# Depthwise-convolution input kept in SBUF for the Vector engine's tiles, with the staged construction of the head-broadcast matrices on GpSimd

A Trainium2 kernel in raw Bass, reviewed for correctness before it was run.

## The reference

~~~python
import math
import jax, jax.numpy as jnp
from jax import lax
import numpy as np
D_MODEL = 1024
BATCH = 1
SEQ = 512
DEPTH = 2
CHUNK = 64
D_FF = 2816
FFN_RES = 0.5
D_CONV = D_MODEL // 2
CONV_A_WIDTH = 31
N_HEADS_B = 8
HEAD_DIM = 64
D_ATTN = N_HEADS_B * HEAD_DIM
Q_BLOCK = 128
CONV_C_WIDTH = 3
D_SHORT = D_MODEL
N_EVEN = (DEPTH + 1) // 2
N_ODD = DEPTH // 2
D_IN_EVEN = 2 * D_CONV + 3 * D_ATTN + N_HEADS_B
D_IN_ODD = 3 * D_SHORT
EPS = 1e-6
kernel_name = "hybrid_conformer_fox_shortconv_trunk"
def rmsnorm(x, g):
    xf = x.astype(jnp.float32)
    y = xf * lax.rsqrt(jnp.mean(xf * xf, axis=-1, keepdims=True) + EPS)
    return (y * g.astype(jnp.float32)).astype(x.dtype)
def swiglu(x, w_gate, w_up, w_down):
    return (jax.nn.silu(x @ w_gate) * (x @ w_up)) @ w_down
def causal_depthwise_conv(x, w):
    k_width = w.shape[0]
    return lax.conv_general_dilated(
        x, w[:, None, :].astype(x.dtype), window_strides=(1,),
        padding=[(k_width - 1, 0)],
        dimension_numbers=("NWC", "WIO", "NWC"),
        feature_group_count=x.shape[-1])
def forgetting_attention(q, k, v, log_f):
    b, s_len, h, dh = q.shape
    nb = s_len // Q_BLOCK
    scale = 1.0 / math.sqrt(dh)
    cum = jnp.cumsum(log_f, axis=1).transpose(0, 2, 1)
    qh = q.transpose(0, 2, 1, 3)
    kh = k.transpose(0, 2, 1, 3)
    vh = v.transpose(0, 2, 1, 3)
    q_blocks = qh.reshape(b, h, nb, Q_BLOCK, dh).transpose(2, 0, 1, 3, 4)
    f_blocks = cum.reshape(b, h, nb, Q_BLOCK).transpose(2, 0, 1, 3)
    q_pos = jnp.arange(s_len).reshape(nb, Q_BLOCK)
    k_pos = jnp.arange(s_len)
    def block(args):
        qi, fi, pi = args
        logits = jnp.einsum("bhqd,bhkd->bhqk", qi, kh,
                            preferred_element_type=jnp.float32) * scale
        logits = logits + fi[..., None] - cum[:, :, None, :]
        logits = jnp.where(k_pos[None, :] <= pi[:, None], logits, -jnp.inf)
        p = jax.nn.softmax(logits, axis=-1)
        return jnp.einsum("bhqk,bhkd->bhqd", p.astype(vh.dtype), vh)
    o = lax.map(block, (q_blocks, f_blocks, q_pos))
    return o.transpose(1, 0, 3, 2, 4).reshape(b, s_len, h * dh)
def even_mixer(h, w_in, b_f, conv_w, conv_b, conv_norm, q_norm, k_norm, w_out):
    b, s_len, _ = h.shape
    z = h @ w_in
    splits = np.cumsum([D_CONV, D_CONV, D_ATTN, D_ATTN, D_ATTN]).tolist()
    u, g, q, k, v, f_logit = jnp.split(z, splits, axis=-1)
    a = u * jax.nn.sigmoid(g)
    a = causal_depthwise_conv(a, conv_w) + conv_b
    a = jax.nn.silu(rmsnorm(a, conv_norm))
    q = rmsnorm(q.reshape(b, s_len, N_HEADS_B, HEAD_DIM), q_norm)
    k = rmsnorm(k.reshape(b, s_len, N_HEADS_B, HEAD_DIM), k_norm)
    v = v.reshape(b, s_len, N_HEADS_B, HEAD_DIM)
    log_f = jax.nn.log_sigmoid(f_logit.astype(jnp.float32) + b_f.astype(jnp.float32))
    o = forgetting_attention(q, k, v, log_f)
    return jnp.concatenate([a, o.astype(a.dtype)], axis=-1) @ w_out
def odd_mixer(h, w_in, conv_w, w_out):
    z = h @ w_in
    gate_b, gate_c, hh = jnp.split(z, 3, axis=-1)
    y = gate_b * causal_depthwise_conv(gate_c * hh, conv_w)
    return y @ w_out
def setup_inputs(seed: int = 0) -> dict:
    key = jax.random.key(seed)
    ks = iter(jax.random.split(key, 32))
    f32 = jnp.float32
    def nrm(shape, fan_in):
        return jax.random.normal(next(ks), shape, f32) * (fan_in ** -0.5)
    def gain(shape):
        return 1.0 + 0.02 * jax.random.normal(next(ks), shape, f32)
    return {
        "x": jax.random.normal(next(ks), (BATCH, SEQ, D_MODEL), f32),
        "ffn1_norm": gain((DEPTH, D_MODEL)),
        "ffn1_w_gate": nrm((DEPTH, D_MODEL, D_FF), D_MODEL),
        "ffn1_w_up": nrm((DEPTH, D_MODEL, D_FF), D_MODEL),
        "ffn1_w_down": nrm((DEPTH, D_FF, D_MODEL), D_FF),
        "mix_norm": gain((DEPTH, D_MODEL)),
        "ffn2_norm": gain((DEPTH, D_MODEL)),
        "ffn2_w_gate": nrm((DEPTH, D_MODEL, D_FF), D_MODEL),
        "ffn2_w_up": nrm((DEPTH, D_MODEL, D_FF), D_MODEL),
        "ffn2_w_down": nrm((DEPTH, D_FF, D_MODEL), D_FF),
        "ev_w_in": nrm((N_EVEN, D_MODEL, D_IN_EVEN), D_MODEL),
        "ev_b_f": jax.random.uniform(next(ks), (N_EVEN, N_HEADS_B), f32, 1.0, 5.0),
        "ev_conv_w": nrm((N_EVEN, CONV_A_WIDTH, D_CONV), CONV_A_WIDTH),
        "ev_conv_b": 0.01 * jax.random.normal(next(ks), (N_EVEN, D_CONV), f32),
        "ev_conv_norm": gain((N_EVEN, D_CONV)),
        "ev_q_norm": gain((N_EVEN, HEAD_DIM)),
        "ev_k_norm": gain((N_EVEN, HEAD_DIM)),
        "ev_w_out": nrm((N_EVEN, D_CONV + D_ATTN, D_MODEL), D_CONV + D_ATTN),
        "od_w_in": nrm((N_ODD, D_MODEL, D_IN_ODD), D_MODEL),
        "od_conv_w": nrm((N_ODD, CONV_C_WIDTH, D_SHORT), CONV_C_WIDTH),
        "od_w_out": nrm((N_ODD, D_SHORT, D_MODEL), D_SHORT),
    }
def reference(x, ffn1_norm, ffn1_w_gate, ffn1_w_up, ffn1_w_down, mix_norm,
              ffn2_norm, ffn2_w_gate, ffn2_w_up, ffn2_w_down,
              ev_w_in, ev_b_f, ev_conv_w, ev_conv_b, ev_conv_norm, ev_q_norm,
              ev_k_norm, ev_w_out, od_w_in, od_conv_w, od_w_out):
    for layer in range(DEPTH):
        x = x + FFN_RES * swiglu(rmsnorm(x, ffn1_norm[layer]), ffn1_w_gate[layer],
                                 ffn1_w_up[layer], ffn1_w_down[layer])
        h = rmsnorm(x, mix_norm[layer])
        if layer % 2 == 0:
            i = layer // 2
            x = x + even_mixer(h, ev_w_in[i], ev_b_f[i], ev_conv_w[i], ev_conv_b[i],
                               ev_conv_norm[i], ev_q_norm[i], ev_k_norm[i], ev_w_out[i])
        else:
            i = layer // 2
            x = x + odd_mixer(h, od_w_in[i], od_conv_w[i], od_w_out[i])
        x = x + FFN_RES * swiglu(rmsnorm(x, ffn2_norm[layer]), ffn2_w_gate[layer],
                                 ffn2_w_up[layer], ffn2_w_down[layer])
    return x
_drawn_inputs = setup_inputs
def setup_inputs(seed=0):
    import zlib
    import numpy as np
    out = dict(_drawn_inputs(seed))
    spreads = {}
    factors = {'ffn1_norm': 3.495,
     'ffn2_norm': 4.824,
     'ev_conv_b': 5.274,
     'ev_conv_norm': 4.657,
     'ev_q_norm': 8.0,
     'ev_k_norm': 8.0}
    for name, (base, spread) in spreads.items():
        noise = np.random.default_rng([zlib.crc32(name.encode()), seed]).standard_normal(out[name].shape)
        drawn = base * np.exp(spread * noise) if base else spread * noise
        out[name] = __import__('jax').numpy.asarray(drawn.astype(out[name].dtype))
    for name, factor in factors.items():
        out[name] = (out[name] * factor).astype(out[name].dtype)
    return out
~~~

## The kernel before

This version passed the check below.

Parts that the change does not touch are left out, as marked.

~~~python
import math
from contextlib import ExitStack
import concourse.bass as bass
from concourse import mybir
P = 128
BANKS = 8
EPS = 1e-6
MASKED = -1.0e30
class Phase:
    def __init__(self, kind, units, row_tiles, **more):
        self.kind, self.units, self.row_tiles = kind, units, row_tiles
        self.groups = units // 4
        self.norm = more.get("norm")
        self.next_norm = more.get("next_norm")
        self.gate = more.get("gate")
        self.source = more.get("source")
        self.weights = more.get("weights")
        self.factor = more.get("factor", 1.0)
        self.next = None
def plan(phases):
    unit = pair = gate_act = h = 0
    for n, ph in enumerate(phases):
# ... lines 23 to 33 left out
def trunk(nc, t_in, out):
    f32, f32r = mybir.dt.float32, mybir.dt.float32r
    ACT, ALU, AX = mybir.ActivationFunctionType, mybir.AluOpType, mybir.AxisListType
    x_in = t_in["x"]
    _, S, D = x_in.shape
    FF = t_in["ffn1_w_gate"].shape[2]
    CONV = t_in["ev_conv_w"].shape[2]
    TAPS = t_in["ev_conv_w"].shape[1]
    TAPS_C = t_in["od_conv_w"].shape[1]
    HEADS = t_in["ev_b_f"].shape[1]
    HD = t_in["ev_q_norm"].shape[1]
    ATT = HEADS * HD
    KD, KF, TB = D // P, FF // P, S // P
    CB, AB = CONV // P, ATT // P
    HALF = KF // 2
    QK = 2 * AB
# ... lines 50 to 71 left out
    A_GATE, VP, A_OUT = phases[2], phases[4], phases[5]
    LAST = phases[-1]
# ... lines 74 to 83 left out
    ROW = 4 * S
    SLOT = P * HALF
    x = own("x", [P, KD, S])
    XG = room(2 * KD * ROW)
    xg_hi, xg_lo = at("xg_hi", [P, KD, S], f32r, XG), at("xg_lo", [P, KD, S], f32r, XG + KD * ROW)
    H = room(2 * KF * ROW)
# ... lines 90 to 93 left out
    GATE, ACTED, SCALED, HID = room(2 * ROW), room(2 * ROW), room(ROW), room(ROW)
# ... lines 95 to 101 left out
    WIDE = 2 * P
    ident, ones = own("ident", [P, P]), own("ones", [P, P])
    ident_r, mask_r = own("ident_r", [P, P], f32r), own("mask_r", [P, P + WIDE], f32r)
    GAINS = 6 * KD
    GAIN_COL = [(n % 3 * 2 + n // 3) * KD for n in range(6)]
    FIRST = 2 * KD
    V_CB, V_CN, V_OD = GAINS, GAINS + CB, GAINS + 2 * CB
    V_Q = V_OD + TAPS_C * KD
    NVEC = V_Q + 2
# ... lines 111 to 127 left out
    VAT = H + 4 * AB * ROW
    v_hi, v_lo = at("v_hi", [P, TB, ATT], f32r, VAT), at("v_lo", [P, TB, ATT], f32r, VAT + TB * ATT * 4)
    wf_hi, wf_lo = at("wf_hi", [P, KD, P], f32r, VAT), at("wf_lo", [P, KD, P], f32r, VAT + KD * P * 4)
    CAT = VAT + 2 * TB * ATT * 4
# ... lines 132 to 134 left out
    AIN = CAT + 2 * KD * ROW
# ... lines 136 to 142 left out
    NORM_AT = H + (AB + 2) * ROW
# ... lines 144 to 151 left out
    NPROD = 4
# ... lines 153 to 157 left out
    HALF_ROWS = [TB, TB // 2]
    PT = [XG + 2 * sum(HALF_ROWS) * WIDE * 4 * par for par in range(2)]
# ... lines 160 to 163 left out
    NPR = 8
    PROBS_B = PT[1] + 2 * sum(HALF_ROWS) * WIDE * 4
# ... lines 166 to 174 left out
    DVE_TILES, ACT_TILES = [0, 2], [1, 3]
    TAPS_A, TAPS_QK = [0, 4, 3, 4, 4, 4, 4, 4], [2, 2, 4, 2, 4, 1, 4, 4]
    assert sum(TAPS_A) + sum(TAPS_QK[:2]) == TAPS
    TAPS_T = 1
    ACT_TAPS_A, ACT_TAPS_QK, ACT_TAPS_V, ACT_TAPS_T = [3, 3, 4, 3], [2, 3, 4, 4, 4, 4, 4, 4], [4, 4, 4], 2
    assert sum(ACT_TAPS_A) + sum(ACT_TAPS_QK) + sum(ACT_TAPS_V) + 4 * ACT_TAPS_T == TAPS * len(ACT_TILES)
    HEAD_ORDER = [half * AB + j for j in range(AB) for half in range(2)]
    CUM_AT = 6
    V_FANS = [(1, 2), (2, 1), (3, 1)]
    Q_ORDER = [TB - 1, TB - 2, 1, 0]
    TILES = HEADS * TB
    PAIRS = TILES // 2
    CHUNKS = PAIRS // 2
    INV_AT, TURN_AT, PT_AT, PV_AT, OUT_AT = 1, 2, 3, 5, 8
    STEPS = TB * (AB - 1) + OUT_AT + 2
    NEXT_SPLIT = (12, 14)
# ... lines 191 to 197 left out
    A_SQ, A_SUM = [4, 6, 8, 14], PAIRS
    assert sorted(Q_ORDER) == list(range(TB))
    MERGE_AT = (STEPS - 4, STEPS - 3)
    SILU_AT = [(0, 2), (0, 3), (1, 0), (1, 1)]
    SRC = {"h": (h_hi, h_lo), "y": (y_hi, y_lo)}
    def raws(ap):
        return ap.bitcast(f32)
    with ExitStack() as ctx:
        bank = [ctx.enter_context(nc.psum_tensor(f"bank{i}", [P, S], f32)) for i in range(BANKS)]
        def sem(name):
            return ctx.enter_context(nc.semaphore(name))
# ... lines 209 to 221 left out
        ssq_done, mean_ready, root_ready, rstd_ready = (
            sem("ssq_done"), sem("mean_ready"), sem("root_ready"), sem("rstd_ready"))
        gate_scaled, gate_acted, gate_ready, pair_out = (
            sem("gate_scaled"), sem("gate_acted"), sem("gate_ready"), sem("pair_out"))
        hhi_ready, hlo_ready = sem("hhi_ready"), sem("hlo_ready")
        step = sem("step")
        wf_cleared, wfhi_ready, wflo_ready, f_done = (
            sem("wf_cleared"), sem("wfhi_ready"), sem("wflo_ready"), sem("f_done"))
        col_done, col_ready = sem("col_done"), sem("col_ready")
        lf_abs, lf_exp, lf_log, cum_ready = (
            sem("lf_abs"), sem("lf_exp"), sem("lf_log"), sem("cum_ready"))
        cum_cleared, cumhi_ready, cumlo_ready = sem("cum_cleared"), sem("cumhi_ready"), sem("cumlo_ready")
        a_rstd, conv_moved, v_done = sem("a_rstd"), sem("conv_moved"), sem("v_done")
        inv_ready, probs_ready = sem("inv_ready"), sem("probs_ready")
        pt_cleared = sem("pt_cleared")
        fan_ready, rsel_ready, rsel_step = sem("fan_ready"), sem("rsel_ready"), sem("rsel_step")
        qk_out, qk_sq, qk_sum = sem("qk_out"), sem("qk_sq"), sem("qk_sum")
        qk_mean, qk_root, qk_rstd, qk_fanned = sem("qk_mean"), sem("qk_root"), sem("qk_rstd"), sem("qk_fanned")
        qk_scaled, qkhi_ready, qklo_ready = sem("qk_scaled"), sem("qkhi_ready"), sem("qklo_ready")
        vhi_ready, vlo_ready = sem("vhi_ready"), sem("vlo_ready")
        scores_done, max_ready, exp_done = sem("scores_done"), sem("max_ready"), sem("exp_done")
        probs_turned, pthi_ready, ptlo_ready, pv_done = (
            sem("probs_turned"), sem("pthi_ready"), sem("ptlo_ready"), sem("pv_done"))
        ohi_ready, olo_ready = sem("ohi_ready"), sem("olo_ready")
        conv_done, a_sq, a_added, a_sum = sem("conv_done"), sem("a_sq"), sem("a_added"), sem("a_sum")
# ... lines 247 to 261 left out
        def _(sp):
            def load(ph, g, u):
# ... lines 264 to 285 left out
                else:
                    sp.wait_ge(wlo_ready, g * 4 + (ph.unit0 + u - 3))
                sp.dma_start(unit_view(ph, raw, u), src).then_inc(w_arrived[u], 16)
            def load_vectors():
                for n, name in enumerate(("mix_norm", "ffn2_norm")):
# ... lines 291 to 308 left out
            QD = D // len(x_arrived)
# ... lines 310 to 330 left out
        def _(pool):
# ... lines 332 to 335 left out
            pool.affine_select(out=ident[:, :], in_=ident[:, :], compare_op=ALU.not_equal, fill=1.0, base=0,
                               pattern=[[-1, P]], channel_multiplier=1).then_inc(consts_ready, 1)
            pool.memset(head_sel[:, :, :], 0.0).then_inc(sel_ready, 1)
            pool.wait_ge(sel_ready, 1)
# ... lines 340 to 346 left out
            pool.affine_select(out=mask_r[:, P:2 * P], in_=raws(mask_r[:, P:2 * P]), compare_op=ALU.is_ge,
                               fill=MASKED, base=0, pattern=[[-1, P]], channel_multiplier=1).then_inc(sel_ready, 1)
            def add_squares(norm):
                if norm:
# ... lines 351 to 353 left out
                with pool.Fori(0, KD // 2) as g:
                    for half in range(2):
                        pool.wait_ge(sq_ready, g * 2 + (KD * norm + half + 1))
                        pool.tensor_tensor(sq_sum[:, :], sq_sum[:, :], sq[:, half, :], ALU.add)\
                            .then_inc(sq_added, 1)
                        pool.wait_ge(sq_added, g * 2 + (KD * norm + half + 1))
            pool_taps = [0]
            def add_taps(n):
                for m in range(pool_taps[0], min(pool_taps[0] + n, TAPS * len(ACT_TILES))):
                    b, shift = ACT_TILES[m // TAPS], m % TAPS
                    if shift == 0:
                        continue
                    p = m - m // TAPS - 1
                    pool.wait_ge(tap_made, m + 1)
                    if p:
                        pool.wait_ge(tap_added, p)
                    pool.tensor_tensor(conv[:, b, shift:S], conv[:, b, shift:S], tap_prod[:, p % NPROD, 0:S - shift],
                                       ALU.add).then_inc(tap_added, 1)
                pool_taps[0] += n
            def gates(ph):
                pool.wait_ge(rstd_ready, ph.norm + 1)
                n = ph.units // 2
                def one(f, par):
                    src = gate if ph.gate == "none" else acted
                    if ph.gate == "none":
                        pool.wait_ge(gate_scaled, f + (ph.pair0 + 1))
                    else:
                        pool.wait_ge(gate_acted, f + (ph.act0 + 1))
                    if not isinstance(f, int) or ph.pair0 + f > 0:
                        pool.wait_ge(pair_out, f + ph.pair0)
                    pool.tensor_tensor(scaled[:, :], src[:, par, :], rstd[:, :], ALU.mult).then_inc(gate_ready, 1)
                one(0, 0)
                one(1, 1)
# ... lines 387 to 395 left out
            for ph in phases:
# ... lines 397 to 399 left out
                    pool.wait_ge(unit_done, ph.unit0)
                    pool.memset(raws(wf_hi[:, :, :]), 0.0).then_inc(wf_cleared, 1)
                    pool.memset(raws(wf_lo[:, :, :]), 0.0).then_inc(wf_cleared, 1)
                if ph.kind == "pair":
                    gates(ph)
                if ph.kind == "single":
                    with pool.Fori(0, KD) as f:
                        pool.wait_ge(conv3_done, f + 1)
                        tile = c_out[:, bass.ds(f, 1), :]
                        pool.tensor_tensor(tile, tile, rstd[:, :].unsqueeze(1), ALU.mult).then_inc(y_gated, 1)
                if ph is A_GATE:
                    pool.wait_ge(pair_out, ph.pair0 + CB)
                    for n in range(2):
                        pool.memset(head_fan[n][:, :, :], 0.0).then_inc(fan_ready, 1)
                    pool.wait_ge(fan_ready, 2)
                    for n in range(2):
                        for half in range(2):
                            view = head_fan[n][:, half::2, :].rearrange("r j (a c) -> r j a c", a=2)
                            pool.affine_select(out=view, in_=view, compare_op=ALU.not_equal, fill=1.0,
                                               base=-2 * (half * AB + n * AB // 2),
                                               pattern=[[-2, AB // 2], [-1, 2], [0, HD]], channel_multiplier=1)\
                                .then_inc(fan_ready, 1)
                    pool.wait_ge(fan_ready, 6)
                    pool.wait_ge(rstd_ready, 2)
                    pool.wait_ge(gate_acted, ph.act0 + CB)
                    pool.memset(raws(row_sel[:, :, :]), 0.0).then_inc(rsel_step, 1)
                    for n, off in enumerate(range(0, P, 32)):
                        pool.wait_ge(rsel_step, n + 1)
                        done = rsel_ready if off == P - 32 else rsel_step
                        pool.affine_select(out=row_sel[:, :, :], in_=raws(row_sel[:, :, :]), compare_op=ALU.not_equal,
                                           fill=1.0, base=-off, pattern=[[-1, HEADS], [0, P]],
                                           channel_multiplier=1).then_inc(done, 1)
                    for n in range(QK):
                        add_taps(ACT_TAPS_QK[n])
                        if n == CUM_AT - 1:
                            pool.memset(raws(cum_r[:, :]), 0.0).then_inc(cum_cleared, 1)
                            pool.memset(raws(ncum_r[:, :]), 0.0).then_inc(cum_cleared, 1)
                if ph is VP:
                    add_taps(sum(ACT_TAPS_V))
                    pool.wait_ge(unit_done, ph.unit0 + ph.units)
                    for par in range(2):
                        for pt in (pt_hi[par], pt_lo[par]):
                            for c in range(2):
                                pool.memset(raws(pt[c][:, HALF_ROWS[c] - 1, 0:P]), 0.0).then_inc(pt_cleared, 1)
                    pool.wait_ge(ssq_done, 2)
                    for t in range(STEPS):
                        if 0 <= t - INV_AT < PAIRS:
# ... lines 447 to 453 left out
                        if t in A_SQ[1:]:
# ... lines 455 to 459 left out
                            pool.tensor_tensor(sq_sum[:, :], first, sq[:, b % 2, :], ALU.add).then_inc(a_added, 1)
                    pool.wait_ge(a_rstd, 1)
                    for b in range(CB):
                        pool.tensor_tensor(conv[:, b, :], conv[:, b, :], rstd[:, :], ALU.mult).then_inc(a_scaled, 1)
# ... lines 464 to 468 left out
        def _(act):
            act.dma_start(first_rows[:, :], t_in["ffn1_norm"].rearrange("l (k p) -> (l k) p", p=P))\
                .then_inc(first_arrived, 16)
            def split_hi(ph, g, u):
# ... lines 473 to 482 left out
                else:
                    act.wait_ge(w_arrived[u % 4], g * 16 + 16 * (i // 4 + 1))
                    act.wait_ge(unit_done, g * 4 + (i - 1))
                act.activation(w_hi[:, u % 2, 0:n], raw[:, u % 4, 0:n], ACT.Copy).then_inc(whi_ready, 1)
            def new_x(j, half, norm):
                act.wait_ge(x_new, j + (KD * norm + 1))
                if not isinstance(j, int) or KD * norm + j >= 2:
                    act.wait_ge(sq_added, j + (KD * norm - 1))
                one = bass.ds(j, 1)
                act.activation(xg_hi[:, one, :], x[:, one, :], ACT.Copy, scale=vec[:, bass.ds(j + GAIN_COL[norm], 1)])\
                    .then_inc(xhi_ready, 1)
                act.activation(sq[:, half:half + 1, :], x[:, one, :], ACT.Square).then_inc(sq_ready, 1)
            def norm_root(ready, n, mean, out_root, done):
                act.wait_ge(ready, n)
                act.activation(out_root, mean, ACT.Sqrt).then_inc(done, 1)
            def pair(ph):
                def group(g):
                    first = isinstance(g, int) and g == 0
                    for u in range(4):
# ... lines 502 to 506 left out
                        if ph is A_GATE and first and u == 3:
                            act.wait_ge(wf_arrived, 32)
                            act.wait_ge(wf_cleared, 2)
                            act.activation(wf_hi[:, :, 0:HEADS], wf_raw[:, :, :], ACT.Copy).then_inc(wfhi_ready, 1)
                        if first and u == 0:
                            norm_root(mean_ready, ph.norm + 1, mean_sq[:, :], root[:, :], root_ready)
                            split_hi(ph, g, 3)
                        if u % 2 == 0 and ph.gate != "none":
                            func = ACT.Silu if ph.gate == "silu" else ACT.Sigmoid
                            act.wait_ge(gate_scaled, f + (ph.pair0 + 1))
                            if not first:
                                act.wait_ge(gate_ready, f + (ph.pair0 - 1))
                            act.activation(acted[:, par, :], gate[:, par, :], func).then_inc(gate_acted, 1)
                        if ph is A_GATE and not first:
                            conv_taps(ACT_TAPS_A[u])
                        if u % 2 == 1 and ph.gate == "silu":
                            act.wait_ge(pair_out, f + (ph.pair0 + 1))
                            act.activation(h_hi[:, bass.ds(f, 1), :], hid[:, :], ACT.Copy).then_inc(hhi_ready, 1)
                run_groups(ph, group)
            def run_groups(ph, group):
# ... lines 527 to 558 left out
            def send(j, par):
# ... lines 560 to 567 left out
                act.activation(out_rows[:, par, :, :], bank[6 + par][:, :].rearrange("p (t c) -> p t c", t=TB),
                               ACT.Copy).then_inc(out_staged, 1)
                act.wait_ge(out_staged, j + 1)
                act.dma_start(out[0].rearrange("(t p) d -> p t d", p=P)[:, :, bass.ds(j * P, P)],
                              out_rows[:, par, :, :]).then_inc(out_sent[par], 16)
            act_taps = [0]
            def conv_taps(n):
                for m in range(act_taps[0], min(act_taps[0] + n, TAPS * len(ACT_TILES))):
                    b, shift = ACT_TILES[m // TAPS], m % TAPS
                    k = TAPS - 1 - shift
                    wk = conv_w[:, k * CB + b:k * CB + b + 1]
                    if shift == 0:
                        act.wait_ge(pair_out, A_GATE.pair0 + b + 1)
                        act.activation(conv[:, b, :], a_in[:, b, :], ACT.Identity, scale=wk,
                                       bias=vec[:, V_CB + b:V_CB + b + 1]).then_inc(tap_made, 1)
# ... lines 583 to 599 left out
            def conv_silu(b):
# ... lines 601 to 603 left out
                act.wait_ge(a_acted, b + 1)
                act.activation(cat_hi[:, b, :], a_act[b][:, :], ACT.Copy).then_inc(ahi_ready, 1)
            def attention(ph):
                for t in range(STEPS):
# ... lines 608 to 616 left out
                    if 0 <= t - PT_AT < PAIRS:
                        for i in (2 * (t - PT_AT), 2 * (t - PT_AT) + 1):
# ... lines 619 to 623 left out
                            act.activation(pt_hi[par][chunk % 2][:, 0:qb + 1, c0:c0 + P],
                                           bank[4 + par][:, 0:(qb + 1) * P].rearrange("p (k q) -> p k q", q=P),
                                           ACT.Copy).then_inc(pthi_ready, 1)
                    if t < PAIRS:
                        for i in (2 * t, 2 * t + 1):
# ... lines 629 to 638 left out
                    if t in A_SQ:
                        n = A_SQ.index(t)
                        if n < 2:
                            act.wait_ge(conv_done, 1)
                            act.wait_ge(tap_added, (TAPS - 1) * n)
                        elif n == 2:
                            act.wait_ge(tap_added, (TAPS - 1) * 2)
                        else:
                            act.wait_ge(conv_done, 2)
                        norm_squares((0, 1, 3, 2)[n], n)
                    if t == A_SUM + 1:
                        norm_root(am_ready, 1, a_mean[:, :], a_root[:, :], ar_ready)
            act.wait_ge(consts_ready, 3)
            act.activation(ident_r[:, :], ident[:, :], ACT.Copy).then_inc(identr_ready, 1)
            act.wait_ge(first_ready, 1)
            new_x(0, 0, 0)
# ... lines 655 to 660 left out
            for ph in phases:
# ... lines 662 to 667 left out
                elif ph.kind == "single":
                    for i in range(ph.units):
                        split_hi(ph, i // 4, i % 4 + 2)
                        act.wait_ge(y_out, i + 1)
                        act.activation(y_hi[:, i, :], hid[:, :], ACT.Copy).then_inc(yhi_ready, 1)
                elif ph.kind == "qk":
                    act.wait_ge(vec_ready, 2)
                    act.activation(qk_gain[:, 0:1], vec[:, V_Q:V_Q + 1], ACT.Copy, scale=1.0 / math.sqrt(HD))\
                        .then_inc(qgain_ready, 1)
                    act.activation(qk_gain[:, 1:2], vec[:, V_Q + 1:V_Q + 2], ACT.Copy).then_inc(qgain_ready, 1)
                    for i in range(ph.units):
                        if i == AB + 1:
                            norm_root(qk_mean, 1, h_mean[:, :], h_root[:, :], qk_root)
                        split_hi(ph, i // 4, i % 4 + 2)
                        act.wait_ge(qk_out, i + 1)
                        if i >= 4:
                            act.wait_ge(qk_sum, i - 3)
                        act.activation(qk_sq_at[i % 4], qk_raw[:, i, :], ACT.Square).then_inc(qk_sq, 1)
                        if i == 1:
                            act.wait_ge(conv_done, 1)
                            act.activation(bank[7][:, :], a_in[:, DVE_TILES[1], :], ACT.Copy).then_inc(conv_moved, 1)
                        if i == 1:
                            act.wait_ge(lf_abs, 1)
                            act.activation(lf[2][:, :], lf[1][:, :], ACT.Exp, scale=-1.0).then_inc(lf_exp, 1)
                            act.wait_ge(lf_exp, 1)
                            act.activation(lf[3][:, :], lf[2][:, :], ACT.Ln, bias=1.0).then_inc(lf_log, 1)
                        if i == CUM_AT:
                            act.wait_ge(cum_ready, 1)
                            act.wait_ge(cum_cleared, 2)
                            for r in range(0, P, HD):
                                act.activation(cum_r[r:r + HEADS, :], cum[:, :], ACT.Copy).then_inc(cumhi_ready, 1)
                                act.activation(ncum_r[r:r + HEADS, :], cum[:, :], ACT.Copy, scale=-1.0)\
                                    .then_inc(cumhi_ready, 1)
                        conv_taps(ACT_TAPS_QK[i])
                elif ph.kind == "v":
# ... lines 703 to 713 left out
                    qk_high(4)
                    act.wait_ge(col_ready, 1)
                    for tb in range(TB):
                        if tb < TB - 1:
                            act.wait_ge(v_done, tb + 1)
                        else:
                            act.wait_ge(unit_done, ph.unit0 + ph.units)
# ... lines 721 to 724 left out
        def _(dve):
# ... lines 726 to 745 left out
                    .then_inc(wlo_ready, 1)
            def xg_low(j, norm):
                dve.wait_ge(xhi_ready, j + (KD * norm + 1))
                one = bass.ds(j, 1)
                dve.scalar_tensor_tensor(xg_lo[:, one, :], x[:, one, :], vec[:, bass.ds(j + GAIN_COL[norm], 1)],
                                         raws(xg_hi[:, one, :]), ALU.mult, ALU.subtract).then_inc(xlo_ready, 1)
            def invert(mean, rough_, corr_, out_):
                link(dve.tensor_tensor(corr_, rough_, rough_, ALU.mult))
                link(dve.scalar_tensor_tensor(corr_, corr_, -0.5, mean, ALU.mult, ALU.mult))
                return dve.scalar_tensor_tensor(out_, corr_, 1.5, rough_, ALU.add, ALU.mult)
            tap_order = [(b, n) for b in DVE_TILES for n in range(TAPS)]
            taps, tap_step = [0], {}
            def conv_taps(n, late=False):
                for b, shift in tap_order[taps[0]:taps[0] + n]:
                    k = TAPS - 1 - shift
                    wk = conv_w[:, k * CB + b:k * CB + b + 1]
                    src = a_in[:, b, :] if late else bank[7][:, :]
                    if shift == 0:
                        if b == DVE_TILES[0]:
                            dve.wait_ge(pair_out, A_GATE.pair0 + b + 1)
                        else:
                            dve.wait_ge(conv_moved, 1)
                        op = dve.tensor_scalar(conv[:, b, :], src, wk, vec[:, V_CB + b:V_CB + b + 1],
                                               ALU.mult, ALU.add)
                    else:
                        dve.wait_ge(step, tap_step[b])
                        op = dve.scalar_tensor_tensor(conv[:, b, shift:S], src[:, 0:S - shift], wk,
                                                      conv[:, b, shift:S], ALU.mult, ALU.add)
                    if k == 0:
                        op.then_inc(conv_done, 1)
                    else:
                        links[0] += 1
                        op.then_inc(step, 1)
                        tap_step[b] = links[0]
                taps[0] += n
            def pair(ph):
                def group(g):
                    first = isinstance(g, int) and g == 0
                    for u in range(4):
# ... lines 785 to 807 left out
                        if u % 2 == 0:
                            dve.tensor_tensor(gate[:, half, :], bank[u][:, :], rstd[:, :], ALU.mult)\
                                .then_inc(gate_scaled, 1)
                            if ph is A_GATE:
                                conv_taps(TAPS_A[4 * g + u])
                            continue
                        dve.wait_ge(gate_ready, f + (ph.pair0 + 1))
                        if ph.gate == "silu":
                            dve.tensor_tensor(hid[:, :], bank[u][:, :], scaled[:, :], ALU.mult).then_inc(pair_out, 1)
                            dve.wait_ge(hhi_ready, f + (ph.h0 + 1))
                            one = bass.ds(f, 1)
                            dve.tensor_tensor(h_lo[:, one, :], hid[:, :].unsqueeze(1), raws(h_hi[:, one, :]),
                                              ALU.subtract).then_inc(hlo_ready, 1)
                        elif ph.gate == "sigmoid":
                            dst = bank[7][:, :] if f == DVE_TILES[0] else a_in[:, f, :]
                            dve.tensor_tensor(dst, bank[u][:, :], scaled[:, :], ALU.mult).then_inc(pair_out, 1)
                            conv_taps(TAPS_A[4 * g + u])
                        else:
                            c1, o1 = c_in[:, bass.ds(f, 1), :], c_out[:, bass.ds(f, 1), :]
                            dve.tensor_tensor(c1, bank[u][:, :].unsqueeze(1), scaled[:, :].unsqueeze(1), ALU.mult)\
                                .then_inc(pair_out, 1)
                            dve.wait_ge(pair_out, f + (ph.pair0 + 1))
                            for s in range(TAPS_C):
                                wk = vec[:, bass.ds(f + (V_OD + (TAPS_C - 1 - s) * KD), 1)]
                                if s == 0:
                                    op = dve.tensor_scalar(o1, c1, wk, None, ALU.mult)
                                else:
                                    o_, c_ = c_out[:, bass.ds(f, 1), s:S], c_in[:, bass.ds(f, 1), 0:S - s]
# ... lines 836 to 899 left out
            def conv_norm(t):
# ... lines 901 to 910 left out
                if t == A_SUM + 4:
                    link(dve.tensor_tensor(a_corr[:, :], a_rough[:, :], a_rough[:, :], ALU.mult))
                    link(dve.scalar_tensor_tensor(a_corr[:, :], a_corr[:, :], -0.5, a_mean[:, :], ALU.mult, ALU.mult))
                    dve.scalar_tensor_tensor(rstd[:, :], a_corr[:, :], 1.5, a_rough[:, :], ALU.add, ALU.mult)\
                        .then_inc(a_rstd, 1)
            def attention(ph):
                head_mean(2)
# ... lines 918 to 923 left out
                qk_low(3)
                dve.wait_ge(cumhi_ready, 2 * (P // HD))
                for r in range(32, P, HD):
                    dve.tensor_tensor(cum_r[r:r + HEADS, :], cum[:, :], raws(cum_r[0:HEADS, :]), ALU.subtract)\
# ... lines 928 to 936 left out
                for t in range(STEPS):
# ... lines 938 to 947 left out
                    for par in range(2):
                        j = every(t, OUT_AT + par, TB, AB)
                        if j is not None:
                            p0 = par * HD
                            dve.wait_ge(ohi_ready, 2 * j + par + 1)
                            dve.tensor_tensor(cat_lo[p0:p0 + HD, CB + j, :], bank[6 + par][p0:p0 + HD, :],
                                              raws(cat_hi[p0:p0 + HD, CB + j, :]), ALU.subtract).then_inc(olo_ready, 1)
                    if 0 <= t - PT_AT < PAIRS:
                        for i in (2 * (t - PT_AT), 2 * (t - PT_AT) + 1):
                            qb, par, c = tile_of(i)[1], i % 2, i // 4 % 2
                            dve.wait_ge(pthi_ready, i + 1)
                            dst = (slice(None), slice(0, qb + 1), slice(qb % 2 * P, (qb % 2 + 1) * P))
                            dve.tensor_tensor(pt_lo[par][c][dst],
                                              bank[4 + par][:, 0:(qb + 1) * P].rearrange("p (k q) -> p k q", q=P),
                                              raws(pt_hi[par][c][dst]), ALU.subtract).then_inc(ptlo_ready, 1)
                    if QK - 3 + t < QK:
                        qk_low(QK - 3 + t)
                    conv_taps(TAPS_T, late=True)
                    conv_norm(t)
                    if t in NEXT_SPLIT:
                        split_lo(ph, 0, 4 + NEXT_SPLIT.index(t))
            dve.wait_ge(first_turned, 1)
            dve.tensor_copy(vec[:, 0:FIRST], bank[7][:, 0:FIRST]).then_inc(first_ready, 1)
            for j in range(KD + 1):
                if j < KD:
                    dve.wait_ge(x_turned, j + 1)
                    dve.tensor_copy(x[:, j, :], bank[4 + j % 2][:, :]).then_inc(x_new, 1)
                if j == 2:
                    split_lo(phases[0], 0, 0)
                if j:
# ... lines 978 to 981 left out
            for ph in phases:
# ... lines 983 to 999 left out
                elif ph.kind == "qk":
                    dve.wait_ge(col_done, 1)
                    dve.tensor_copy(rstd_col[:, :].unsqueeze(2),
                                    bank[4][:, :].rearrange("p (t c) -> p t c", t=TB)[:, :, 0:1]).then_inc(col_ready, 1)
                    for i in range(ph.units):
                        if i == AB + 1:
# ... lines 1006 to 1029 left out
        def _(pe):
            def product(dst, a, b, start, stop):
                pe.matmul(dst, a[0], b[0], start=start, stop=False)
                pe.matmul(dst, a[0], b[1], start=False, stop=False)
# ... lines 1034 to 1036 left out
            def run_groups(ph, group):
# ... lines 1038 to 1040 left out
                if ph.groups > peeled:
                    with pe.Fori(peeled, ph.groups) as g:
                        group(g)
            def projection(ph, g, u, wait_x=False, before=None):
                if before is None:
                    pe.wait_ge(wlo_ready, g * 4 + (ph.unit0 + u + 1))
# ... lines 1047 to 1055 left out
            def pair(ph):
                def group(g):
                    first = isinstance(g, int) and g == 0
                    for u in range(4):
                        if not first:
                            pe.wait_ge((gate_scaled, pair_out)[u % 2], g * 2 + (ph.pair0 + u // 2 - 1))
                        projection(ph, g, u, wait_x=first and u == 0,
                                   before=turn_in if first and u == 0 and ph is phases[0] else None)
# ... lines 1064 to 1126 left out
            X_LAST = KD * 6
            def turn_out(j, half):
                pe.wait_ge(x_new, j + (X_LAST + 1))
                if not isinstance(j, int) or j >= 2:
# ... lines 1131 to 1152 left out
            def attention():
                def scores(t):
# ... lines 1155 to 1176 left out
                    for h, rows, dst in both:
                        pe.matmul(dst[:, c0:c0 + WIDE], ident_r[:, :], mask_r[:, P - m0:P - m0 + WIDE],
                                  start=False, stop=True).then_inc(scores_done, 1)
                def turn(t):
                    if t == 0:
# ... lines 1182 to 1206 left out
                for t in range(STEPS):
                    if t < PAIRS:
                        scores(t)
                    if t == A_SUM:
                        pe.wait_ge(exp_done, 2 * t)
                        pe.wait_ge(a_added, CB - 1)
                        pe.matmul(bank[3][:, :], ones[:, :], sq_sum[:, :], start=True, stop=True).then_inc(a_sum, 1)
                    if QK - 3 + t < QK:
                        fan(QK - 3 + t)
                    for par in range(2):
                        chunk = every(t, PV_AT + par, 2, CHUNKS)
                        if chunk is not None:
                            weigh(chunk, par)
                    if 0 <= t - TURN_AT < PAIRS:
                        turn(t - TURN_AT)
                    if t in MERGE_AT:
                        n = MERGE_AT.index(t)
                        pe.wait_ge(wlo_ready, A_OUT.unit0 + n + 1)
                        merge_part(A_OUT, 0, n, list(range(CB - 1)))
            def fan(n):
                if n == 0:
                    pe.wait_ge(fan_ready, 6)
                    pe.wait_ge(col_ready, 1)
                if n % AB == 0:
                    pe.wait_ge(qk_rstd, n // AB + 1)
                if n >= 2:
                    pe.wait_ge(qk_scaled, n - 1)
                pe.matmul(bank[(4 if n < AB else 6) + n % 2][:, :], head_fan[n // AB][:, n % AB, :], head_rstd[n // AB][:, :],
                          start=True, stop=True).then_inc(qk_fanned, 1)
            def head_sum(n):
                pe.wait_ge(qk_sq, n + 1)
                if n == AB:
                    pe.wait_ge(qk_mean, 1)
                pe.matmul(bank[6][0:2 * HEADS, :], head_sel[:, HEAD_ORDER[n], :], qk_sq_at[n % 4],
                          start=n % AB == 0, stop=n % AB == AB - 1).then_inc(qk_sum, 1)
# ... lines 1242 to 1244 left out
            for ph in phases:
# ... lines 1246 to 1251 left out
                elif ph.kind == "single":
                    for i in range(ph.units):
                        if i >= 4:
                            pe.wait_ge(y_out, i - 3)
                        else:
                            pe.wait_ge((gate_scaled, pair_out)[i % 2], ph.pair_end - 1 + i // 2)
                        projection(ph, i // 4, i % 4)
                elif ph.kind == "qk":
# ... lines 1260 to 1265 left out
                    for i in range(ph.units):
                        if i >= 4:
                            pe.wait_ge(qk_out, i - 3)
                        else:
                            pe.wait_ge((gate_scaled, pair_out)[i % 2], A_GATE.pair0 + CB - 1 + i // 2)
                        projection(ph, i // 4, i % 4)
                        if i >= 2:
# ... lines 1273 to 1276 left out
                elif ph.kind == "v":
                    for u in range(ph.units):
                        pe.wait_ge(wlo_ready, ph.unit0 + u + 1)
                        wh, wl = weights(ph, u)
                        for tb in range(TB):
# ... lines 1282 to 1290 left out
                            elif u == ph.units - 1:
                                last.then_inc(v_done, 1)
                            if (u, tb) in ((0, 0), (0, 1)):
                                head_sum(QK - 2 + tb)
                            elif (u, tb) in V_FANS:
                                fan(2 + V_FANS.index((u, tb)))
                    pe.wait_ge(cumlo_ready, 2 * (P // HD))
                    pe.wait_ge(rsel_ready, 1)
                    attention()
_INS = ["x", "ffn1_norm", "ffn1_w_gate", "ffn1_w_up", "ffn1_w_down", "mix_norm", "ffn2_norm", "ffn2_w_gate",
        "ffn2_w_up", "ffn2_w_down", "ev_w_in", "ev_b_f", "ev_conv_w", "ev_conv_b", "ev_conv_norm", "ev_q_norm",
        "ev_k_norm", "ev_w_out", "od_w_in", "od_conv_w", "od_w_out"]
def kernel(**inputs):
# ... lines 1304 to 1308 left out
    for name in _INS:
        a = np.ascontiguousarray(inputs[name])
        arrays[f"in_{name}"] = a
        t_in[name] = nc.dram_tensor(f"in_{name}", a.shape, mybir.dt.from_np(a.dtype), kind="ExternalInput").ap()
    out = nc.dram_tensor("out", inputs["x"].shape, mybir.dt.float32, kind="ExternalOutput").ap()
# ... lines 1314 to 1316 left out
~~~

## The change

The Vector engine's two convolution tiles used to be read from PSUM bank 7, except by tile 2's taps in attention (`late=True`): tile 0 was written there directly and tile 2 was copied there by ScalarE. This version writes every tile to `a_in` and reads it from SBUF, so the bank-7 copy, `conv_moved` and the `late` switch go away. Because `a_in[:, 0, :]` is now live until the first convolution ends, `head_fan[1]` is built later, after `conv_done` reaches 1. TensorE therefore waits for each of the two fan matrices separately.

~~~diff
--- before.py
+++ after.py
@@ -230,9 +230,9 @@
         col_done, col_ready = sem("col_done"), sem("col_ready")
         lf_abs, lf_exp, lf_log, cum_ready = (
             sem("lf_abs"), sem("lf_exp"), sem("lf_log"), sem("cum_ready"))
         cum_cleared, cumhi_ready, cumlo_ready = sem("cum_cleared"), sem("cumhi_ready"), sem("cumlo_ready")
-        a_rstd, conv_moved, v_done = sem("a_rstd"), sem("conv_moved"), sem("v_done")
+        a_rstd, v_done = sem("a_rstd"), sem("v_done")
         inv_ready, probs_ready = sem("inv_ready"), sem("probs_ready")
         pt_cleared = sem("pt_cleared")
         fan_ready, rsel_ready, rsel_step = sem("fan_ready"), sem("rsel_ready"), sem("rsel_step")
         qk_out, qk_sq, qk_sum = sem("qk_out"), sem("qk_sq"), sem("qk_sum")
@@ -369,8 +369,18 @@
                         pool.wait_ge(tap_added, p)
                     pool.tensor_tensor(conv[:, b, shift:S], conv[:, b, shift:S], tap_prod[:, p % NPROD, 0:S - shift],
                                        ALU.add).then_inc(tap_added, 1)
                 pool_taps[0] += n
+            def build_fan(n):
+                pool.memset(head_fan[n][:, :, :], 0.0).then_inc(fan_ready, 1)
+                pool.wait_ge(fan_ready, 3 * n + 1)
+                for half in range(2):
+                    view = head_fan[n][:, half::2, :].rearrange("r j (a c) -> r j a c", a=2)
+                    pool.affine_select(out=view, in_=view, compare_op=ALU.not_equal, fill=1.0,
+                                       base=-2 * (half * AB + n * AB // 2),
+                                       pattern=[[-2, AB // 2], [-1, 2], [0, HD]], channel_multiplier=1)\
+                        .then_inc(fan_ready, 1)
+                pool.wait_ge(fan_ready, 3 * n + 3)
             def gates(ph):
                 pool.wait_ge(rstd_ready, ph.norm + 1)
                 n = ph.units // 2
                 def one(f, par):
@@ -408,19 +418,9 @@
                         tile = c_out[:, bass.ds(f, 1), :]
                         pool.tensor_tensor(tile, tile, rstd[:, :].unsqueeze(1), ALU.mult).then_inc(y_gated, 1)
                 if ph is A_GATE:
                     pool.wait_ge(pair_out, ph.pair0 + CB)
-                    for n in range(2):
-                        pool.memset(head_fan[n][:, :, :], 0.0).then_inc(fan_ready, 1)
-                    pool.wait_ge(fan_ready, 2)
-                    for n in range(2):
-                        for half in range(2):
-                            view = head_fan[n][:, half::2, :].rearrange("r j (a c) -> r j a c", a=2)
-                            pool.affine_select(out=view, in_=view, compare_op=ALU.not_equal, fill=1.0,
-                                               base=-2 * (half * AB + n * AB // 2),
-                                               pattern=[[-2, AB // 2], [-1, 2], [0, HD]], channel_multiplier=1)\
-                                .then_inc(fan_ready, 1)
-                    pool.wait_ge(fan_ready, 6)
+                    build_fan(0)
                     pool.wait_ge(rstd_ready, 2)
                     pool.wait_ge(gate_acted, ph.act0 + CB)
                     pool.memset(raws(row_sel[:, :, :]), 0.0).then_inc(rsel_step, 1)
                     for n, off in enumerate(range(0, P, 32)):
@@ -430,8 +430,11 @@
                                            fill=1.0, base=-off, pattern=[[-1, HEADS], [0, P]],
                                            channel_multiplier=1).then_inc(done, 1)
                     for n in range(QK):
                         add_taps(ACT_TAPS_QK[n])
+                        if n == 3:
+                            pool.wait_ge(conv_done, 1)
+                            build_fan(1)
                         if n == CUM_AT - 1:
                             pool.memset(raws(cum_r[:, :]), 0.0).then_inc(cum_cleared, 1)
                             pool.memset(raws(ncum_r[:, :]), 0.0).then_inc(cum_cleared, 1)
                 if ph is VP:
@@ -683,11 +686,8 @@
                         if i >= 4:
                             act.wait_ge(qk_sum, i - 3)
                         act.activation(qk_sq_at[i % 4], qk_raw[:, i, :], ACT.Square).then_inc(qk_sq, 1)
                         if i == 1:
-                            act.wait_ge(conv_done, 1)
-                            act.activation(bank[7][:, :], a_in[:, DVE_TILES[1], :], ACT.Copy).then_inc(conv_moved, 1)
-                        if i == 1:
                             act.wait_ge(lf_abs, 1)
                             act.activation(lf[2][:, :], lf[1][:, :], ACT.Exp, scale=-1.0).then_inc(lf_exp, 1)
                             act.wait_ge(lf_exp, 1)
                             act.activation(lf[3][:, :], lf[2][:, :], ACT.Ln, bias=1.0).then_inc(lf_log, 1)
@@ -754,18 +754,15 @@
                 link(dve.scalar_tensor_tensor(corr_, corr_, -0.5, mean, ALU.mult, ALU.mult))
                 return dve.scalar_tensor_tensor(out_, corr_, 1.5, rough_, ALU.add, ALU.mult)
             tap_order = [(b, n) for b in DVE_TILES for n in range(TAPS)]
             taps, tap_step = [0], {}
-            def conv_taps(n, late=False):
+            def conv_taps(n):
                 for b, shift in tap_order[taps[0]:taps[0] + n]:
                     k = TAPS - 1 - shift
                     wk = conv_w[:, k * CB + b:k * CB + b + 1]
-                    src = a_in[:, b, :] if late else bank[7][:, :]
+                    src = a_in[:, b, :]
                     if shift == 0:
-                        if b == DVE_TILES[0]:
-                            dve.wait_ge(pair_out, A_GATE.pair0 + b + 1)
-                        else:
-                            dve.wait_ge(conv_moved, 1)
+                        dve.wait_ge(pair_out, A_GATE.pair0 + b + 1)
                         op = dve.tensor_scalar(conv[:, b, :], src, wk, vec[:, V_CB + b:V_CB + b + 1],
                                                ALU.mult, ALU.add)
                     else:
                         dve.wait_ge(step, tap_step[b])
@@ -818,10 +815,9 @@
                             one = bass.ds(f, 1)
                             dve.tensor_tensor(h_lo[:, one, :], hid[:, :].unsqueeze(1), raws(h_hi[:, one, :]),
                                               ALU.subtract).then_inc(hlo_ready, 1)
                         elif ph.gate == "sigmoid":
-                            dst = bank[7][:, :] if f == DVE_TILES[0] else a_in[:, f, :]
-                            dve.tensor_tensor(dst, bank[u][:, :], scaled[:, :], ALU.mult).then_inc(pair_out, 1)
+                            dve.tensor_tensor(a_in[:, f, :], bank[u][:, :], scaled[:, :], ALU.mult).then_inc(pair_out, 1)
                             conv_taps(TAPS_A[4 * g + u])
                         else:
                             c1, o1 = c_in[:, bass.ds(f, 1), :], c_out[:, bass.ds(f, 1), :]
                             dve.tensor_tensor(c1, bank[u][:, :].unsqueeze(1), scaled[:, :].unsqueeze(1), ALU.mult)\
@@ -961,9 +957,9 @@
                                               bank[4 + par][:, 0:(qb + 1) * P].rearrange("p (k q) -> p k q", q=P),
                                               raws(pt_hi[par][c][dst]), ALU.subtract).then_inc(ptlo_ready, 1)
                     if QK - 3 + t < QK:
                         qk_low(QK - 3 + t)
-                    conv_taps(TAPS_T, late=True)
+                    conv_taps(TAPS_T)
                     conv_norm(t)
                     if t in NEXT_SPLIT:
                         split_lo(ph, 0, 4 + NEXT_SPLIT.index(t))
             dve.wait_ge(first_turned, 1)
@@ -1224,10 +1220,12 @@
                         pe.wait_ge(wlo_ready, A_OUT.unit0 + n + 1)
                         merge_part(A_OUT, 0, n, list(range(CB - 1)))
             def fan(n):
                 if n == 0:
+                    pe.wait_ge(fan_ready, 3)
+                    pe.wait_ge(col_ready, 1)
+                if n == AB:
                     pe.wait_ge(fan_ready, 6)
-                    pe.wait_ge(col_ready, 1)
                 if n % AB == 0:
                     pe.wait_ge(qk_rstd, n // AB + 1)
                 if n >= 2:
                     pe.wait_ge(qk_scaled, n - 1)
~~~

## The check

The check is the build for the chip, then a run in the instruction-level simulator with its race detector on. The run must end, and the outputs must be finite and agree with the reference within bounds. The ways it can end:

A. it passes
B. a data race: two accesses to the same memory (SBUF, PSUM or DRAM) that nothing orders, a PSUM bank conflict among them
C. a semaphore race: a wait that different increments can meet, or an increment or clear that is not ordered with a wait and can change what the wait sees
D. deadlock or hang: instructions wait on each other for ever, whether the build finds the cycle, the simulator stops, or the run times out
E. NaN or inf turns up in an output or on the way
F. wrong values: finite, but they differ from the reference by more than the check allows
G. a read of memory that was never written or still holds another tile's data, or an access out of bounds
H. the build refuses the kernel: no space, an operand or instruction that the hardware rules do not allow, or a check of the builder such as low-precision accumulation
I. the chip stops the program with an error

## The review, before the run

**The reused row.** `AIN = CAT + 2 * KD * ROW` puts `a_in` in rows 40 to 43 of the 44-row H area. Row 40, tile 0, was formerly unused by the convolution. Each `head_fan` holds AB·P fp32 per partition, which is 2048 bytes, exactly one ROW. The addresses are in hidden lines, but the new wait implies that `head_fan[1]` lies on row 40. Its writer is Pool, behind `pool.wait_ge(conv_done, 1)`. The row's readers are the 31 taps of tile 0 on VectorE. Each tap waits `step` for its predecessor, and the last one (`k == 0`) increments `conv_done`, so a value of 1 means every read has finished. This closes the WAR hazard.

**The first write of row 40.** VectorE now writes it at pair 0 of A_GATE. FFN1's `h_lo` last occupied the row. That write consumes `bank[1]` of an A_GATE projection, which TensorE issues after all down-projection matmuls. The Trainium skill (TensorE: Matmul & The Clock Gate) says matmuls complete in program order, so the old reads are over.

**`fan_ready` counts.** `build_fan(0)`: the memset gives 1, wait 1, two selects give 3, wait 3. `build_fan(1)`: the memset gives 4, wait `3*1+1 = 4`, the selects give 6, wait 6. The second memset cannot issue before Pool has seen 3, so TensorE's `wait_ge(fan_ready, 3)` is met only by fan 0's increments. `fan(n)` uses `head_fan[n // AB]` with AB = 4, and `if n == AB` waits for 6 before the first use of fan 1. `col_ready` is still awaited at n = 0. The two selects touch disjoint `half::2` slices.

**Deadlock.** Tile 0's taps are sum(TAPS_A) = 27 plus 2 + 2 = 31, so `conv_done` reaches 1 at VectorE's QK unit 1. Pool waits for it at n == 3, after adding taps that ScalarE makes at the end of QK unit 3. Those taps follow `qk_out` 4, which VectorE produces after unit 1, so the wait is already satisfied. `fan(4)` first runs in the V phase through `V_FANS`. `cum_cleared` comes later in the same Pool loop, at n = 5, and ScalarE needs it at unit 6. No cycle appears.

**`conv_moved` removed.** Tile 2's first tap now waits `pair_out >= pair0 + 3`, which is VectorE's own write of `a_in[:, 2, :]`. That is the correct RAW edge. The old wait also ordered ScalarE's early QK work before the write of `conv[:, 2, :]`. The visible ScalarE work before that point, such as that on `conv[:, 1, :]`, `tap_prod`, `qk_gain`, `qk_sq_at` and weight splits, does not touch tile 2. ScalarE lost its unit-1 wait on `conv_done`, but the later squares wait on `conv_done` again.

**Tap total for tile 2.** QK units 2 to 7 give 4+2+4+1+4+4 = 19, and 12 attention steps finish it at t = 11. `A_SQ` needs `conv_done` 2 only at t = 14.

**Bank 7.** It loses a writer and a reader and gains none. `fan(5)` and `fan(7)` still write it later.

**Operand rules and numerics.** The taps read two SBUF operands that both start at partition 0, so the quadrant-mismatch hang described in the Trainium skill (VectorE: DVE Perf Modes) does not apply. The same form already ran as `late=True`. Values are fp32 in either memory, so results are unchanged. Contention with GpSimd for the shared port affects only time.

**Build.** The visible call with `late=True` is updated, and every visible use of `conv_moved` is gone.

**Least trusted place.** The hidden layout near `AIN`. If another buffer such as `wf_raw`, or `head_fan[0]`, also used row 40, the pair-0 write or the tile-0 taps would race with it. The visible code gives no sign of that: `head_fan[1]` is a full ROW, and it lived from the end of A_GATE into attention, so nothing else could share its bytes over that span.

Chances: A 0.86, B 0.07, C 0.01, D 0.02, E 0.005, F 0.015, G 0.01, H 0.01, I 0.00.

Forecast: A.

## The result

The version passed the check. It also gave the right result on a Trainium2 chip.

## An earlier try

An earlier version of this change failed with a data race:

~~~text
RaceCondition: Single-core race (core 0)
WRITE(head_fan1_115) without proper synchronization with prior op READ(a_in_99) which is DVE instruction #214, but this WRITE is only synchronized with DVE instructions through #213.
Prior Instruction I-3430 : DVE TensorScalarPtr wait:S[step]>=29 out=[dt.float32@conv_97_set+23:[[2048, 128], [1, 489]]] in=[dt.float32@a_in_99_set:[[2048, 128], [1, 489]], dt.float32@conv_w_70_set+28:[[124, 128], [1, 1]], dt.float32@conv_97_set+23:[[2048, 128], [1, 489]]] op0=AluOpType.mult reverse0=False op1=AluOpType.add reverse1=False apply_transpose=False is_tensor_scalar_addr=False is_scalar_tensor_tensor=True is_tensor_tensor_scan=False negate_second_output=False  update:S[step]++1
Current Instruction I-906 :  PL Memset out=[dt.float32@head_fan1_115_set:[[512, 16], [1, 512]]] mode=Const constant=0  update:S[fan_ready]++1
~~~

From that version to this one:

~~~diff
--- before.py
+++ after.py
@@ -364,18 +364,28 @@
                     if shift == 0:
                         continue
                     p = m - m // TAPS - 1
                     pool.wait_ge(tap_made, m + 1)
                     if p:
                         pool.wait_ge(tap_added, p)
                     pool.tensor_tensor(conv[:, b, shift:S], conv[:, b, shift:S], tap_prod[:, p % NPROD, 0:S - shift],
                                        ALU.add).then_inc(tap_added, 1)
                 pool_taps[0] += n
+            def build_fan(n):
+                pool.memset(head_fan[n][:, :, :], 0.0).then_inc(fan_ready, 1)
+                pool.wait_ge(fan_ready, 3 * n + 1)
+                for half in range(2):
+                    view = head_fan[n][:, half::2, :].rearrange("r j (a c) -> r j a c", a=2)
+                    pool.affine_select(out=view, in_=view, compare_op=ALU.not_equal, fill=1.0,
+                                       base=-2 * (half * AB + n * AB // 2),
+                                       pattern=[[-2, AB // 2], [-1, 2], [0, HD]], channel_multiplier=1)\
+                        .then_inc(fan_ready, 1)
+                pool.wait_ge(fan_ready, 3 * n + 3)
             def gates(ph):
                 pool.wait_ge(rstd_ready, ph.norm + 1)
                 n = ph.units // 2
                 def one(f, par):
                     src = gate if ph.gate == "none" else acted
                     if ph.gate == "none":
                         pool.wait_ge(gate_scaled, f + (ph.pair0 + 1))
                     else:
                         pool.wait_ge(gate_acted, f + (ph.act0 + 1))
@@ -403,40 +413,33 @@
                 if ph.kind == "pair":
                     gates(ph)
                 if ph.kind == "single":
                     with pool.Fori(0, KD) as f:
                         pool.wait_ge(conv3_done, f + 1)
                         tile = c_out[:, bass.ds(f, 1), :]
                         pool.tensor_tensor(tile, tile, rstd[:, :].unsqueeze(1), ALU.mult).then_inc(y_gated, 1)
                 if ph is A_GATE:
                     pool.wait_ge(pair_out, ph.pair0 + CB)
-                    for n in range(2):
-                        pool.memset(head_fan[n][:, :, :], 0.0).then_inc(fan_ready, 1)
-                    pool.wait_ge(fan_ready, 2)
-                    for n in range(2):
-                        for half in range(2):
-                            view = head_fan[n][:, half::2, :].rearrange("r j (a c) -> r j a c", a=2)
-                            pool.affine_select(out=view, in_=view, compare_op=ALU.not_equal, fill=1.0,
-                                               base=-2 * (half * AB + n * AB // 2),
-                                               pattern=[[-2, AB // 2], [-1, 2], [0, HD]], channel_multiplier=1)\
-                                .then_inc(fan_ready, 1)
-                    pool.wait_ge(fan_ready, 6)
+                    build_fan(0)
                     pool.wait_ge(rstd_ready, 2)
                     pool.wait_ge(gate_acted, ph.act0 + CB)
                     pool.memset(raws(row_sel[:, :, :]), 0.0).then_inc(rsel_step, 1)
                     for n, off in enumerate(range(0, P, 32)):
                         pool.wait_ge(rsel_step, n + 1)
                         done = rsel_ready if off == P - 32 else rsel_step
                         pool.affine_select(out=row_sel[:, :, :], in_=raws(row_sel[:, :, :]), compare_op=ALU.not_equal,
                                            fill=1.0, base=-off, pattern=[[-1, HEADS], [0, P]],
                                            channel_multiplier=1).then_inc(done, 1)
                     for n in range(QK):
                         add_taps(ACT_TAPS_QK[n])
+                        if n == 3:
+                            pool.wait_ge(conv_done, 1)
+                            build_fan(1)
                         if n == CUM_AT - 1:
                             pool.memset(raws(cum_r[:, :]), 0.0).then_inc(cum_cleared, 1)
                             pool.memset(raws(ncum_r[:, :]), 0.0).then_inc(cum_cleared, 1)
                 if ph is VP:
                     add_taps(sum(ACT_TAPS_V))
                     pool.wait_ge(unit_done, ph.unit0 + ph.units)
                     for par in range(2):
                         for pt in (pt_hi[par], pt_lo[par]):
                             for c in range(2):
@@ -1212,20 +1215,22 @@
                             weigh(chunk, par)
                     if 0 <= t - TURN_AT < PAIRS:
                         turn(t - TURN_AT)
                     if t in MERGE_AT:
                         n = MERGE_AT.index(t)
                         pe.wait_ge(wlo_ready, A_OUT.unit0 + n + 1)
                         merge_part(A_OUT, 0, n, list(range(CB - 1)))
             def fan(n):
                 if n == 0:
+                    pe.wait_ge(fan_ready, 3)
+                    pe.wait_ge(col_ready, 1)
+                if n == AB:
                     pe.wait_ge(fan_ready, 6)
-                    pe.wait_ge(col_ready, 1)
                 if n % AB == 0:
                     pe.wait_ge(qk_rstd, n // AB + 1)
                 if n >= 2:
                     pe.wait_ge(qk_scaled, n - 1)
                 pe.matmul(bank[(4 if n < AB else 6) + n % 2][:, :], head_fan[n // AB][:, n % AB, :], head_rstd[n // AB][:, :],
                           start=True, stop=True).then_inc(qk_fanned, 1)
             def head_sum(n):
                 pe.wait_ge(qk_sq, n + 1)
                 if n == AB:
~~~

## Which parts matter

Each of these was run through the same check:

- the change without its part at lines 234 to 234 (from `a_rstd, conv_moved, v_done = sem("a_rstd"), sem("conv_moved"), sem("v_`) of the kernel before: passed the check

## Why

The riskiest place is the row that tile 0 of `a_in` now shares with `head_fan[1]`. The earlier try settles that the two overlap: the detector set `WRITE(head_fan1_115)`, a Pool memset, against `READ(a_in_99)`, a VectorE tap.

The tap's output starts at `conv_97_set+23` and covers 489 elements. Since 512 − 23 = 489, it is the shift-23 tap of tile 0.

The code gives the same number. In the earlier try Pool built both matrices right after `pool.wait_ge(pair_out, ph.pair0 + CB)`. VectorE raises that count at the last `a_in` write, before it runs `conv_taps(TAPS_A[7])`.

By then TAPS_A has issued 0+4+3+4+4+4+4 = 23 taps, which are shifts 0 to 22. Shift 23 is the first tap that the wait cannot cover. This agrees with "only synchronized with DVE instructions through #213" and the read being #214. In the kernel before, the same Pool order was safe because tile 0 was in bank 7.

The final version puts `pool.wait_ge(conv_done, 1)` before `build_fan(1)`. Each tap after the first waits for its predecessor with `dve.wait_ge(step, tap_step[b])`. Only the tap with `k == 0`, shift 30, raises `conv_done`. A value of 1 therefore stands behind all 31 reads of tile 0.

The consumer's counts moved with the producer. `build_fan(0)` takes `fan_ready` to 3 and waits there. `build_fan(1)` then takes it to 4 and 6. TensorE waits 3 at `n == 0` and 6 at `n == AB`, where `head_fan[n // AB]` first selects matrix 1. Had both memsets still come first, a value of 3 would have meant two memsets and one select, with matrix 0 possibly half built (not run).

The new Pool wait does not close a cycle. Tile 0 needs 27 taps from TAPS_A and 2+2 more, so it ends in VectorE's QK unit 1. If Pool adds the `ACT_TAPS_A` taps in lines not shown, it reaches the wait after adding taps that ScalarE makes after its unit-3 square, which itself waits for `qk_out` 4. VectorE's unit 1 comes earlier.

The second VectorE tile lost `conv_moved`. Its first tap now waits `dve.wait_ge(pair_out, A_GATE.pair0 + b + 1)` with b = 2, the count raised by the write of `a_in[:, 2, :]`. Its taps are 4+2+4+1+4+4 = 19 in the QK units, and 12 more end at t = 11. The square that needs `conv_done` 2 comes at t = 14.

The values keep their meaning: the source is fp32 in both places, and the tap order and operations are unchanged.

The run that left out the edit to the semaphore declaration also passed. It shows that a declared but unused `conv_moved` does no harm. That edit is tidying.

The evidence does not separate the other parts: no run keeps the delayed `build_fan(1)` and restores TensorE's old wait of 6 at `n == 0`. The addresses of `head_fan[0]` and of the other buffers near `AIN` are not printed. That they do not collide rests on the passing run.

## On a chip

This version also gave the right result on a Trainium2 chip, so no failure of it is known. The Trainium skill (VectorE: DVE Perf Modes) says that two consecutive Vector instructions with a true dependence and no semaphore can read stale data on the chip, and the code covers the tap chain with `step`. Whether the two SBUF inputs of each tap after the first now slow GpSimd's reads is a timing question that nothing shown measures.

## The review in hindsight

The forecast was right. The deciding step was to ask why a wait on the convolution had appeared in front of a matrix build, and to conclude that "the new wait implies that `head_fan[1]` lies on row 40". The earlier try's race report confirms that overlap, and the review's chain from `step` to `conv_done` is the ordering that removed the race. Its counts for `fan_ready` and for the 31 taps also hold.

The paragraph on bank 7 counts one writer lost where the diff takes away two, VectorE's write of tile 0 and ScalarE's copy of tile 2; this has no effect on the outcome. The main gap is in the paragraph on the least trusted place. It says that the matrix "lived from the end of A_GATE into attention, so nothing else could share its bytes over that span". The newly live span of tile 0 begins earlier, at pair 0 of A_GATE. The argument leaves the stretch from pair 0 to pair 3 uncovered, and only the run with the race detector closes it. The 0.07 kept for a data race was a fair price for that.

The review did not work out what the old Pool order would have done. Adding the first seven entries of TAPS_A would have shown that `pair_out` covers only 23 of the 31 reads.

## What to carry to other kernels

When a change moves an operand from PSUM into SBUF, list every buffer that shares the new address and compare its first write with the last read of the moved operand, and the moved operand's first write with the last access of whatever held the address before. A semaphore raised when a buffer is written covers at most the reads that are ordered before that write, not those after it; here `pair_out` covered 23 taps out of 31. Wait on a count that is raised only once the last reader is done, and check that each other reader is chained to it or is an earlier compute instruction of the same engine. When a build is split in two, recount the shared semaphore so that each value a consumer waits for can be reached only by the increments of the pieces it needs.
